# A change to a kernel

A Trainium2 kernel in raw Bass. Each change is traced through the code before it is run; then its result is given, and at the end why.

## The inputs

From the reference program:

~~~python
D_MODEL = 1024
BATCH = 1
SEQ = 512
DEPTH = 1
DEC_BATCH = 8
DEC_SEQ = 4
PAST_LEN = 1024
PAGE_SIZE = 128
HEAD_DIM = 64
CONV_CH = D_MODEL // 4
WINDOWS = (128, 512, 2048)
DILATIONS = (1, 4, 16)
N_DIL_GROUPS = len(WINDOWS)
HEADS_PER_GROUP = (D_MODEL - CONV_CH) // (N_DIL_GROUPS * HEAD_DIM)
N_ATTN_HEADS = N_DIL_GROUPS * HEADS_PER_GROUP
ATTN_WIDTH = N_ATTN_HEADS * HEAD_DIM
N_STEPS = WINDOWS[0] // DILATIONS[0]
N_KEYS = N_STEPS + 1
BLK = 128
CONV_K = 3
N_BUCKETS = 32
MAX_DISTANCE = WINDOWS[-1]
N_EXPERTS = 64
TOP_K = 8
N_ROUTE_GROUPS = 8
TOPK_GROUPS = 4
D_EXPERT = D_MODEL // 4
ROUTED_SCALE = 2.5
MOE_CHUNK = 512
RMS_EPS = 1e-6
N_PROJ = 3 * ATTN_WIDTH + 3 * CONV_CH
kernel_name = 'hymba_dilated_swa_shortconv_moe_step'
~~~

The reference program's inputs, by name, type and shape:

~~~text
x_prompt: float32 [1, 512, 1024]
x_sample: float32 [8, 4, 1024]
c_prompt: float32 [1, 1024]
c_sample: float32 [8, 1024]
cache_k_w128: float32 [1, 8, 128, 4, 64]
cache_v_w128: float32 [1, 8, 128, 4, 64]
cache_k_w512: float32 [1, 8, 512, 4, 64]
cache_v_w512: float32 [1, 8, 512, 4, 64]
cache_k_w2048: float32 [1, 8, 1024, 4, 64]
cache_v_w2048: float32 [1, 8, 1024, 4, 64]
state_conv: float32 [1, 8, 2, 256]
rel_bias: float32 [32, 12]
norm1_g: float32 [1, 1024]
norm2_g: float32 [1, 1024]
w_ada: float32 [1, 1024, 6144]
b_ada: float32 [1, 6144]
w_in: float32 [1, 1024, 3072]
q_norm_g: float32 [1, 64]
k_norm_g: float32 [1, 64]
conv_w: float32 [1, 3, 256]
w_o: float32 [1, 1024, 1024]
w_router: float32 [1, 1024, 64]
b_router: float32 [1, 64]
w_gate_e: float32 [1, 64, 1024, 256]
w_up_e: float32 [1, 64, 1024, 256]
w_down_e: float32 [1, 64, 256, 1024]
w_gate_s: float32 [1, 1024, 256]
w_up_s: float32 [1, 1024, 256]
w_down_s: float32 [1, 256, 1024]
~~~

## The kernel

This version passes the check below. Parts that the changes do not touch are left out, as marked.

~~~python
from contextlib import ExitStack
import numpy as np
import concourse.bass as bass
from concourse import mybir
F32 = mybir.dt.float32
BF16 = mybir.dt.bfloat16
I32 = mybir.dt.int32
ALU = mybir.AluOpType
ACT = mybir.ActivationFunctionType
AX = mybir.AxisListType.X
P = 128
D = 1024
KD = D // P
SEQ = 512
DIL = 4
PT_ = SEQ // DIL
B = 8
T = 4
NS = B * T
NTOK = SEQ + NS
TILES = 5
SAMPLE = 4
ORDER = [4, 0, 1, 2, 3]
G = 3
H = 4
DH = 64
GW = H * DH
AW = G * GW
CC = 256
NE = 64
FE = 256
NPROJ = 3 * AW + 3 * CC
WB = (128, 512, 1024)
DILS = (1, 4, 16)
STEPS = 128
NEG = -1.0e30
EPS = 1e-6
SEC = 6 * D
ADA_W = 256
ADA_N = SEC // ADA_W
ADA_1 = 2 * D // ADA_W
PJ_W = 384
WO_W = (384, 384, 256)
RING = 3
KB = 3
VB = 7
SLOT = KD * PJ_W
NVEC = 9
VL = 2 * P
KEYS = (128, 128, 64)
SEG = tuple(k + NS for k in KEYS)
SOFF = (0, SEG[0], SEG[0] + SEG[1])
SW = sum(SEG)
HROW = D + NE
TR = NTOK + P
ET = 2
MAXT = NE + NTOK * 8 // P + ET
def bucket(dist):
    if dist < 16:
        return dist
    large = 16 + int(np.float32(np.log(np.float32(dist) / np.float32(16))) / np.float32(np.log(2048 / 16))
                     * np.float32(16))
    return min(large, 31)
CST = {}
# ... lines 65 to 69 left out
CSTW = _off
def constants():
    c = np.zeros((P, CSTW), np.float32)
    def put(name, a):
        o, w = CST[name]
        c[:, o:o + w] = a
# ... lines 76 to 108 left out
    ohp = np.zeros((33, NVEC, VL), np.float32)
    for v in range(NVEC):
        for y in range(VL):
# ... lines 112 to 120 left out
            if ok:
                ohp[bucket(dist), v, y] = 1.0
            else:
                ohp[32, v, y] = NEG
    ohs = np.zeros((32, T, SW), np.float32)
    for t in range(T):
        for g in range(G):
            for l in range(KEYS[g]):
                j = (STEPS + t - l) if g == 0 else (KEYS[g] - l)
                if 0 <= j <= STEPS:
                    ohs[bucket(j * DILS[g]), t, SOFF[g] + l] = 1.0
            for n in range(NS):
                j = (t - n % T) if g == 0 else 0
                if j >= 0:
                    ohs[bucket(j), t, SOFF[g] + KEYS[g] + n] = 1.0
    sel = np.zeros((G * H, G, T, P), np.float32)
    for g in range(G):
        for h in range(H):
            for p in range(P):
                if p // NS == h:
                    sel[g * H + h, g, p % T, p] = 1.0
    return {"k_cst": c, "k_ohp": ohp.reshape(33, -1), "k_ohs": ohs.reshape(32, -1), "k_sel": sel.reshape(G * H, -1)}
KSEG = (((0, 0, 256), (1, 256, 384)), ((1, 0, 128), (2, 128, 384)))
def row_writes():
    out, total, sample_q = [], [0, 0, 0], 0
    for z in range(20):
        sample = ORDER[z % 5] == SAMPLE
        if z < 10:
            sample_q += 16 * sample
            out.append(("q", sample_q) if sample else (None, 0))
        else:
            total[z % 3] += 16 if sample else 32
            out.append((z % 3, total[z % 3]))
    return out, total
KN_OUT, KOUT = row_writes()
YB = (0, 1, 4, 5)
def ring_items():
    items = [("ada", i) for i in range(ADA_1)]
    slots = [i % RING for i in range(ADA_1)]
    chunks = NPROJ // PJ_W
    items += [("proj", 0)]
    slots += [0]
    for c in range(chunks):
        if c + 1 < chunks:
            items += [("proj", c + 1)]
            slots += [(c + 1) % 2]
        items += [("ada", ADA_1 + 2 * c), ("ada", ADA_1 + 2 * c + 1)]
        slots += [2, 2]
    items += [("wo", 0), ("wo", 1), ("wo", 2), ("sgate", 0), ("sup", 0), ("sdown", 0)]
    slots += [0, 1, 2, 0, 1, 2]
    return items, slots
def build(nc, a, out):
    (y_p, y_s, kp0, vp0, kp1, vp1, kp2, vp2, conv_p, ks0, vs0, ks1, vs1, ks2, vs2, conv_s) = out
# ... lines 174 to 176 left out
    mods_d = nc.dram_tensor("mods_d", [1 + B, SEC], F32, kind="Internal").ap()
    new_d = nc.dram_tensor("new_d", [3, NS, AW], F32, kind="Internal").ap()
    bias_d = nc.dram_tensor("bias_d", [G * H, NVEC * VL], F32, kind="Internal").ap()
    h2_d = nc.dram_tensor("h2_d", [TR, HROW], F32, kind="Internal").ap()
    y_d = nc.dram_tensor("y_d", [TR, D], F32, kind="Internal").ap()
# ... lines 182 to 188 left out
    with ExitStack() as ctx:
        mem = ctx.enter_context(nc.sbuf_tensor("mem", [P, 53100], F32))
        top = [0]
        def take(n):
            top[0] += n
            assert top[0] <= 53100, top[0]
            return top[0] - n
        def at(off, *dims, parts=P):
            n = int(np.prod(dims))
            v = mem[0:parts, off:off + n]
            if len(dims) == 2:
                v = v.rearrange("p (a b) -> p a b", a=dims[0])
            elif len(dims) == 3:
                v = v.rearrange("p (a b c) -> p a b c", a=dims[0], b=dims[1])
            return v
        def tensor(*dims, parts=P):
            return at(take(int(np.prod(dims))), *dims, parts=parts)
        def sem(name):
            return ctx.enter_context(nc.semaphore(name))
# ... lines 208 to 211 left out
        m_kn = take(5 * PJ_W)
        m_mod = take(4 * D)
        m_smp = take(7 * D)
        m_att = take(3072)
# ... lines 216 to 223 left out
        v_r = at(m_vr, TILES, AW)
        kn = [at(m_kn + PJ_W * i, PJ_W) for i in range(3)]
        sq = [at(m_kn + PJ_W * (3 + i), PJ_W) for i in range(2)]
        wt = [at(m_kn + PJ_W * i, PJ_W) for i in range(2)]
        m1 = [[at(m_mod + D * (2 * s + i), D) for i in range(2)] for s in range(2)]
        tb = [at(m_mod + NVEC * P * i, NVEC, P) for i in range(2)]
        ohp, ohs = at(m_smp, NVEC * VL, parts=33), at(m_smp + NVEC * VL, T * SW, parts=32)
        sel = at(m_smp + NVEC * VL + T * SW, G, T, P, parts=G * H)
        k_buf = [at(m_smp + D * i, D) for i in range(KB)]
        q_buf = [at(m_smp + D * (KB + i), D) for i in range(KB)]
        prod = at(m_smp + D * 2 * KB, D)
        v_buf = [at(m_smp + D * i, D) for i in range(VB)]
        m2 = [[at(m_smp + D * (3 * s + i), D) for i in range(3)] for s in range(2)]
        h_row = [at(m_att + D * i, D) for i in range(2)]
        junk = at(m_att + 2 * D, D)
        crow = at(m_att, D, parts=1 + B)
        csig = at(m_att + D, D, parts=1 + B)
        sc_t = [at(m_att + 768 * i, 768) for i in range(2)]
        pT_t = [at(m_att + 768 * (2 + i), 768) for i in range(2)]
        bv = at(m_qk, NVEC * VL, parts=G * H)
        bs = at(m_cv, T * SW, parts=G * H)
        upP = at(m_cv, 2, 2 + SEQ)
# ... lines 246 to 248 left out
        def const(name, parts=P, w=None):
            o, width = CST[name]
            return cst[0:parts, o:o + (w or width)]
        cT = tensor(KD * (1 + B))
        mrow = tensor(4, ADA_W, parts=1 + B)
# ... lines 254 to 265 left out
        spT = at(m_kn + 2 * PJ_W, 2 * G, P)
# ... lines 267 to 271 left out
        nmx, zs, rz = (small[:, 48 + 4 * i:50 + 4 * i] for i in range(3))
# ... lines 273 to 276 left out
        RW = TILES * NE
# ... lines 278 to 304 left out
        pb = [ctx.enter_context(nc.psum_tensor(f"pb{i}", [P, 512], F32)) for i in range(8)]
# ... lines 306 to 321 left out
        s_kq = [sem(f"s_kq{i}") for i in range(KB)]
        s_vb = [sem(f"s_vb{i}") for i in range(VB)]
        s_sco, s_snew, s_snT, s_sS, s_smx, s_sex, s_sP, s_sPTp, s_sPT, s_spv, s_sO = (sem(n) for n in (
            "s_sco", "s_snew", "s_snT", "s_sS", "s_smx", "s_sex", "s_sP", "s_sPTp", "s_sPT", "s_spv", "s_sO"))
        s_csx, s_csT, s_cso, s_conv = sem("s_csx"), sem("s_csT"), sem("s_cso"), sem("s_conv")
        s_tb = [sem(f"s_tb{i}") for i in range(2)]
        s_S, s_add, s_mx, s_ex, s_P, s_Tp, s_T, s_O, s_Oe = (sem(n) for n in (
            "s_S", "s_add", "s_mx", "s_ex", "s_P", "s_Tp", "s_T", "s_O", "s_Oe"))
        s_wo, s_wg, s_x1 = sem("s_wo"), sem("s_wg"), sem("s_x1")
        s_caches, s_newrows = sem("s_caches"), sem("s_newrows")
        s_ss2, s_var2, s_sd2, s_h2, s_h2p, s_h2T = (sem(n) for n in (
            "s_ss2", "s_var2", "s_sd2", "s_h2", "s_h2p", "s_h2T"))
        s_h2w = [sem(f"s_h2w{i}") for i in range(2)]
        s_yw = [sem(f"s_yw{i}") for i in range(2)]
        s_lg, s_rz, s_sc, s_su, s_sg, s_hs, s_sd_, s_ysh, s_M, s_G, s_gw, s_rank, s_ecol, s_eT, s_meta = (
            sem(n) for n in ("s_lg", "s_rz", "s_sc", "s_su", "s_sg", "s_hs", "s_sd_", "s_ysh", "s_M", "s_G", "s_gw",
                             "s_rank", "s_ecol", "s_eT", "s_meta"))
# ... lines 339 to 348 left out
        def scale_of(i):
            return {1: "norm1_g", 4: "norm2_g"}.get(ADA_W * i // D)
        def previous_in_slot(n):
            same = [m for m in range(n) if slots_of[m] == slots_of[n]]
            return same[-1] if same else None
        landed = []
        for n, (kind, i) in enumerate(items):
# ... lines 356 to 359 left out
        def ada_row(n, q):
            return ring[slots_of[n]][0:1 + B, KD * ADA_W + ADA_W * q:KD * ADA_W + ADA_W * (q + 1)]
# ... lines 362 to 368 left out
        def ring_uses(kind, i):
            return items.index((kind, i))
        def ada_after(c):
            return (1, 3) if c < 6 else (0, 1)
        def tok(j):
            return slice(P * j, P * j + (NS if j == SAMPLE else P))
        def nt(j):
            return NS if j == SAMPLE else P
        def sc_row(n):
            return n // B, n % B
        def evac_count(z):
            return (s_pjq, z + 1) if z < 20 else (s_pjv, z - 19) if z < 34 else (s_cmul, z - 33)
        @block.sync
        def _(eng):
            eng.dma_start(cst[:], a["k_cst"]).then_inc(s_cst, 16)
            eng.dma_start(crow[0:1, :], a["c_prompt"]).then_inc(s_in, 16)
            eng.dma_start(crow[1:1 + B, :], a["c_sample"]).then_inc(s_in, 16)
# ... lines 386 to 431 left out
            def weights(s, e, i):
                eng.wait_ge(s_up, ET * i + s + 1)
                for q, name in ((0, "w_gate_e"), (1, "w_up_e")):
                    eng.dma_start(wgu[s][:, q], a[name][0, bass.ds(e, 1)].rearrange("e (k p) f -> p (e k) f", p=P)
                                  ).then_inc(s_wgu[s], 16)
                eng.wait_ge(s_dn, 2 * (ET * i + s + 1))
                eng.dma_start(wdn[s], a["w_down_e"][0, bass.ds(e, 1)].rearrange("e (k p) n -> p (e k) n", p=P)
                              ).then_inc(s_wdn[s], 16)
# ... lines 440 to 454 left out
            for j, tt in enumerate(ORDER):
                eng.wait_ge(s_fin, j + 1)
                eng.dma_start(ys if tt == SAMPLE else yp[tt], yf[tt][0:nt(tt), :]).then_inc(s_yout, 16)
            eng.wait_ge(s_caches, 16 * len(copies))
            eng.wait_ge(s_newrows, 16 * 6)
            eng.wait_ge(s_yout, 16 * TILES)
        @block.gpsimd
        def _(eng):
            eng.memset(relb[:], 1.0).then_inc(s_ones, 1)
            eng.dma_start(ohp[:], a["k_ohp"]).then_inc(s_oh, 16)
            eng.dma_start(ohs[:], a["k_ohs"]).then_inc(s_oh, 16)
            eng.dma_start(sel[:], a["k_sel"].rearrange("q (g t p) -> q g t p", g=G, t=T)).then_inc(s_oh, 16)
            eng.wait_ge(s_ones, 1)
            eng.dma_start(relb[0:32, :], a["rel_bias"]).then_inc(s_oh, 16)
# ... lines 469 to 473 left out
            def mod_out(i):
                eng.wait_ge(s_mrow, i + 1)
                eng.dma_start(mods_d[:, ADA_W * i:ADA_W * (i + 1)], mrow[:, i % 4, :]).then_inc(s_modw[i % 4], 16)
            def bcast(dst, sec, sample):
                src = mods_d[1:1 + B, D * sec:D * (sec + 1)] if sample else mods_d[0:1, D * sec:D * (sec + 1)]
                if sample:
                    for t in range(T):
                        yield dst[t:NS:T, :], src
                else:
                    yield dst, src.to_broadcast([P, D])
# ... lines 484 to 487 left out
            for n in range(G * B):
                g, b = sc_row(n)
                if n >= KB:
                    eng.wait_ge(s_sco, n - KB + 1)
                w = KEYS[g]
                rows = k_cache[g][0, b].rearrange("(l r) h d -> l (r h d)", r=DILS[g])
                eng.dma_start(k_buf[n % KB][0:w, 0:(GW if g == 0 else D)], rows[0:w, 0:(GW if g == 0 else D)]
                              ).then_inc(s_kq[n % KB], 16)
                qsrc = new_d[0, T * b:T * (b + 1), GW * g:GW * (g + 1)].unsqueeze(0).to_broadcast([w, T, GW])
                eng.dma_start(q_buf[n % KB][0:w, :].rearrange("p (t n) -> p t n", t=T), qsrc).then_inc(s_kq[n % KB], 16)
                if n % 5 == 2 and n > 2:
                    mod_out(ADA_1 + 4 + 2 * (n // 5 - 1))
                    mod_out(ADA_1 + 5 + 2 * (n // 5 - 1))
            for i in range(ADA_N - 4, ADA_N):
                mod_out(i)
            eng.wait_ge(s_bvw, 16)
            eng.wait_ge(s_h, TILES)
            def bias_table(h):
                for g, v0, nv in ((0, 0, 7), (1, 7, 1), (2, 8, 1)):
                    src = bass.AP(tensor=bias_d.tensor, offset=((g * H + h) * NVEC + v0) * VL,
                                  ap=[[1, P], [VL, nv], [1, P]])
                    eng.dma_start(tb[h % 2][:, v0:v0 + nv, :], src).then_inc(s_tb[h % 2], 16)
            bias_table(0)
            bias_table(1)
            def values(n):
                g, b = sc_row(n)
                if n >= VB:
                    eng.wait_ge(s_spv, n - VB + 1)
                w = KEYS[g]
                rows = v_cache[g][0, b].rearrange("(l r) h d -> l (r h d)", r=DILS[g])
                eng.dma_start(v_buf[n % VB][0:w, 0:(GW if g == 0 else D)], rows[0:w, 0:(GW if g == 0 else D)]
                              ).then_inc(s_vb[n % VB], 16)
            eng.wait_ge(s_sco, G * B)
            for n in range(VB):
                values(n)
            eng.wait_ge(s_add, H)
            bias_table(2)
            for n in range(VB, 2 * VB):
                values(n)
            eng.wait_ge(s_add, 2 * H)
            bias_table(3)
            for n in range(2 * VB, G * B):
                values(n)
            eng.wait_ge(s_spv, G * B)
            for i in range(4):
                eng.wait_ge(s_modw[i], 16 * ((ADA_N - ADA_1) // 4))
            for s in (1, 0):
                for i, sec in ((0, 2), (1, 4), (2, 3)):
                    for dst, src in bcast(m2[s][i], sec, s == 1):
                        eng.dma_start(dst, src).then_inc(s_m2, 16)
            eng.dma_start(wr[:], a["w_router"].rearrange("z (k p) e -> p (z k) e", p=P)).then_inc(s_wr, 16)
            eng.wait_ge(s_add, 16)
            eng.memset(zero[:], 0.0).then_inc(s_zero, 1)
            eng.wait_ge(s_zero, 1)
# ... lines 542 to 557 left out
            def gather(s, t):
                eng.wait_ge(s_ix, gathers)
                eng.reg_add(gathers, gathers, 1)
                eng.wait_ge(s_meta, 1)
                eng.indirect_dma_start(out=xg[s][:], out_offset=None, in_=h2_d,
                                       in_offset=bass.IndirectOffsetOnAxis(ap=ix[s][:, 0:1], axis=0)
                                       ).then_inc(s_ga[s], 16)
# ... lines 565 to 587 left out
        def _(eng):
# ... lines 589 to 642 left out
            for c in range(8):
                for j, tt in enumerate(ORDER if c < 6 else range(3)):
# ... lines 645 to 666 left out
                    if z in early_copies:
                        eng.dma_start(*copies[early_copies.index(z)]).then_inc(s_caches, 16)
            eng.wait_ge(s_pjv, 10)
            for r in range(DIL):
                for g in range(G):
                    skip = max(0, SEQ - WB[g]) // DIL
                    dst = v_prompt[g].rearrange("z y (l r) h d -> (z y r) l (h d)", r=DIL)[r]
                    eng.dma_start(dst, v_r[skip:P, r, GW * g:GW * (g + 1)]).then_inc(s_vout, 16)
            eng.dma_start(new_d[2], v_r[0:NS, SAMPLE, :]).then_inc(s_vout, 16)
            eng.wait_ge(s_snew, 1)
# ... lines 677 to 687 left out
            for u in range(18):
                if u < len(copies) - len(early_copies):
                    eng.dma_start(*copies[len(early_copies) + u]).then_inc(s_caches, 16)
                if u < 16:
                    eng.wait_ge(s_mx, u + 1)
                    i = u % 2
                    eng.activation(sc_t[i][:], sc_t[i][:], ACT.Exp, bias=nmx[:, i:i + 1],
# ... lines 695 to 702 left out
                if u == 1:
                    eng.wait_ge(s_sPTp, 1)
                    eng.activation(spT[:, 0:2, :], pb[7][:, 0:256].rearrange("p (a b) -> p a b", a=2), ACT.Copy)
                    eng.activation(spT[0:64, 2, :], pb[7][0:64, 256:384], ACT.Copy).then_inc(s_sPT, 1)
                if u == 2:
                    eng.wait_ge(s_sPTp, 2)
                    eng.activation(spT[0:NS, 3:6, :], pb[7][0:NS, 0:384].rearrange("p (a b) -> p a b", a=3),
                                   ACT.Copy).then_inc(s_sPT, 1)
                if 1 <= u <= 16:
                    i = (u - 1) % 2
                    if u == 1:
                        eng.wait_ge(s_cout, 32)
                    eng.wait_ge(s_Tp, 2 * u - 1)
                    if u >= 3:
                        eng.wait_ge(s_O, u - 2)
                    eng.activation(pT_t[i][:, 0:512], pb[4][:, :], ACT.Copy).then_inc(s_T, 1)
                    eng.wait_ge(s_Tp, 2 * u)
                    eng.activation(pT_t[i][:, 512:768], pb[5][:, 0:256], ACT.Copy).then_inc(s_T, 1)
            eng.wait_ge(s_spv, G * B)
            for hh in range(2):
                o = pb[7][DH * hh:DH * (hh + 1), 0:384].rearrange("p (q s n) -> p s q n", q=6, s=2)[:, hh]
                eng.activation(catT[DH * hh:DH * (hh + 1), 0:6, SEQ:NTOK], o, ACT.Copy).then_inc(s_sO, 1)
            for i in range(3):
                eng.wait_ge(s_kout[i], KOUT[i])
            eng.wait_ge(s_vout, 16 * (DIL * G + 1))
            for kv, dsts in ((1, k_sample), (2, v_sample)):
                for g in range(G):
                    eng.dma_start(dsts[g][0, :, WB[g] - T:, :, :].rearrange("b t h d -> b t (h d)"),
                                  new_d[kv].rearrange("(b t) n -> b t n", t=T)[:, :, GW * g:GW * (g + 1)]
                                  ).then_inc(s_newrows, 16)
            for j, tt in enumerate(ORDER):
# ... lines 734 to 741 left out
            def sigmoid(j):
                tt = ORDER[j]
                eng.wait_ge(s_lg, j + 1)
                eng.activation(r_sc[0:nt(tt), NE * tt:NE * (tt + 1)], pb[4 + j % 2][0:nt(tt), 0:NE], ACT.Sigmoid
                               ).then_inc(s_sc, 1)
# ... lines 747 to 772 left out
            def x_evac(s, t):
                eng.wait_ge(s_tp, 2 * t + 1)
                eng.activation(xT[s][:, 0:4, :], pb[4][:, :].rearrange("p (k n) -> p k n", k=4), ACT.Copy
                               ).then_inc(s_xa, 1)
# ... lines 777 to 793 left out
        def _(eng):
            ident, flip = const("ident"), const("flip")
            def turn(dst, src, parts):
                return eng.transpose(dst, src, ident[0:parts, 0:parts])
            def ring_in(n):
                eng.wait_ge(s_ring[slots_of[n]], landed[n])
# ... lines 800 to 806 left out
            def ada(i):
                n = ring_uses("ada", i)
                ring_in(n)
                w = ring[slots_of[n]][:, 0:KD * ADA_W].rearrange("p (k n) -> p k n", k=KD)
                if i >= 2:
                    eng.wait_ge(s_mrow, i - 1)
                for k in range(KD):
                    q = 32 * (k % 4)
                    mm = eng.matmul(pb[4 + i % 2][q:q + 1 + B, 0:ADA_W], lhsT=cT[:, 9 * k:9 * k + 9], rhs=w[:, k, :],
                                    start=(k < 4), stop=(k >= KD - 4))
                    if k >= KD - 4:
                        mm.then_inc(s_ada, 1)
            def to_tokens(i):
                eng.wait_ge(s_mrow, i + 1)
                if i >= 2:
                    eng.wait_ge(s_m1, i - 1)
                each = const("each", parts=1 + B)
                eng.matmul(pb[6 + i % 2][:, 0:ADA_W], lhsT=each[:, 0:P], rhs=mrow[:, i % 4, :], start=True, stop=True)
                eng.matmul(pb[6 + i % 2][0:NS, ADA_W:2 * ADA_W], lhsT=each[:, P:P + NS], rhs=mrow[:, i % 4, :],
                           start=True, stop=True).then_inc(s_each, 1)
            eng.wait_ge(s_smallT, 2)
            for i in range(ADA_1):
# ... lines 829 to 902 left out
            for h in (0, 2, 1, 3):
                for g in range(G):
                    hb, q = DH * (h % 2), 2 * g + h // 2
                    c0 = 2 * NS * g + NS * (h // 2)
                    mm = eng.matmul(pb[6 + h % 2][0:NS, c0:c0 + NS], lhsT=kT[hb:hb + DH, q, SEQ:NTOK],
                                    rhs=qT[hb:hb + DH, q, SEQ:NTOK], start=True, stop=True)
            mm.then_inc(s_snew, 1)
            eng.wait_ge(s_csx, 2)
# ... lines 911 to 915 left out
            for g in range(G):
                turn(pb[7][:, SOFF[g]:SOFF[g] + KEYS[g]], st[0:KEYS[g], g, :], KEYS[g])
                last = turn(pb[7][:, SOFF[g] + KEYS[g]:SOFF[g] + SEG[g]], stn[:, g, :], NS)
            last.then_inc(s_sS, 1)
            eng.wait_ge(s_cmul, 2)
            eng.wait_ge(s_cso, 1)
            for u in range(18):
                if u < 16:
                    h, r = u // 4, u % 4
                    hb, q = DH * (h % 2), h // 2
                    lo, hi = pb[2 * (u % 2)], pb[2 * (u % 2) + 1]
                    if u >= 2:
                        eng.wait_ge(s_add, u - 1)
                    eng.matmul(lo[:, :], lhsT=qT[hb:hb + DH, q, tok(r)], rhs=kT[hb:hb + DH, q, 0:SEQ],
                               start=True, stop=True)
                    for g in (1, 2):
                        mm = eng.matmul(hi[:, P * (g - 1):P * g], lhsT=qT[hb:hb + DH, 2 * g + q, tok(r)],
                                        rhs=kT[hb:hb + DH, 2 * g + q, tok(r)], start=True, stop=True)
                    mm.then_inc(s_S, 1)
                if u >= 2:
                    h, r = (u - 2) // 4, (u - 2) % 4
# ... lines 937 to 943 left out
                    for g in (1, 2):
                        mm = eng.matmul(pb[6][hb:hb + DH, P * g:P * (g + 1)],
                                        lhsT=v_r[:, r, GW * g + DH * h:GW * g + DH * (h + 1)],
                                        rhs=pt[:, P * (3 + g):P * (4 + g)], start=True, stop=True)
                    mm.then_inc(s_O, 1)
                if u == 1:
                    eng.wait_ge(s_sP, 1)
                    for g in range(G):
                        last = turn(pb[7][0:KEYS[g], P * g:P * (g + 1)], sp[:, SOFF[g]:SOFF[g] + KEYS[g]], P)
                    last.then_inc(s_sPTp, 1)
                if u == 2:
                    eng.wait_ge(s_sPT, 1)
                    for g in range(G):
                        last = turn(pb[7][0:NS, P * g:P * (g + 1)], sp[:, SOFF[g] + KEYS[g]:SOFF[g] + SEG[g]], P)
                    last.then_inc(s_sPTp, 1)
                if u == 3:
                    eng.wait_ge(s_sPT, 2)
                    for g in range(G):
                        for hp in range(2):
                            q = 2 * g + hp
                            eng.matmul(pb[7][:, 64 * q:64 * (q + 1)], lhsT=v_r[0:NS, SAMPLE, P * q:P * (q + 1)],
                                       rhs=spT[0:NS, 3 + g, 64 * hp:64 * (hp + 1)], start=(q == 0), stop=False,
                                       skip_group_check=True)
                if 3 <= u < 15:
                    for n in range(2 * (u - 3), 2 * (u - 2)):
                        g, b = sc_row(n)
                        w = KEYS[g]
                        eng.wait_ge(s_vb[n % VB], 16 * (n // VB + 1))
                        for hp in range(2):
                            q = 2 * g + hp
                            o = pb[7][:, 64 * q:64 * (q + 1)].rearrange("p (s n) -> p s n", s=2)
                            pr = spT[0:w, g, 64 * hp:64 * (hp + 1)].rearrange("p (s n) -> p s n", s=2)
                            if g == 0:
                                mm = eng.matmul(o[:, :, T * b:T * (b + 1)], lhsT=v_buf[n % VB][0:w, P * hp:P * (hp + 1)],
                                                rhs=pr[:, :, T * b:T * (b + 1)], start=False, stop=(n == 23),
                                                skip_group_check=True)
                            else:
                                for t in range(T):
                                    mm = eng.matmul(o[:, :, T * b + t:T * b + t + 1],
                                                    lhsT=v_buf[n % VB][0:w, GW * t + P * hp:GW * t + P * (hp + 1)],
                                                    rhs=pr[:, :, T * b + t:T * b + t + 1], start=False, stop=(n == 23),
                                                    skip_group_check=True)
                        mm.then_inc(s_spv, 1)
                if 1 <= u <= 16:
                    eng.wait_ge(s_P, u)
                    if u >= 2:
                        eng.wait_ge(s_T, 2 * (u - 1))
                    for m in range(6):
                        mm = eng.matmul((pb[4][:, P * m:P * (m + 1)] if m < 4 else pb[5][:, P * (m - 4):P * (m - 3)]),
                                        lhsT=sc_t[(u - 1) % 2][:, P * m:P * (m + 1)], rhs=flip, start=True, stop=True)
                        if m in (3, 5):
                            mm.then_inc(s_Tp, 1)
            eng.wait_ge(s_Oe, 16)
            eng.wait_ge(s_sO, 2)
            eng.wait_ge(s_conv, 4)
            eng.wait_ge(s_add, 16)
            for o in range(3):
                n = ring_uses("wo", o)
                ring_in(n)
# ... lines 1003 to 1012 left out
            def router(j):
                tt = ORDER[j]
                eng.wait_ge(s_h2T, 2 * j + 2)
                if j >= 2:
                    eng.wait_ge(s_sc, j - 1)
                for k in range(KD):
                    mm = eng.matmul(pb[4 + j % 2][0:nt(tt), 0:NE], lhsT=h2T[:, k, tok(tt)], rhs=wr[:, k, :],
                                    start=(k == 0), stop=(k == KD - 1))
                mm.then_inc(s_lg, 1)
# ... lines 1022 to 1039 left out
            def ranks():
                eng.wait_ge(s_M, 1)
                eng.wait_ge(s_hs, 1)
                for k in range(TILES):
                    for j in range(k + 1):
                        eng.matmul(pb[3][:, NE * k:NE * (k + 1)], lhsT=upper if j == k else ones,
                                   rhs=r_m[:, NE * j:NE * (j + 1)], start=(j == 0), stop=(j == k))
                for j in range(TILES):
                    mm = eng.matmul(pb[3][:, RW:RW + NE], lhsT=ones, rhs=r_m[:, NE * j:NE * (j + 1)],
                                    start=(j == 0), stop=(j == TILES - 1))
                mm.then_inc(s_rank, 1)
# ... lines 1051 to 1073 left out
            def shared_down(u):
                tt, half = ORDER[u // 2], u % 2
                if u >= 4:
                    eng.wait_ge(s_ysh, u - 3)
                for f in range(2):
                    mm = eng.matmul(pb[YB[u % 4]][0:nt(tt), :], lhsT=hs[:, f, tok(tt)], rhs=wd[:, f, 512 * half:512 * half + 512],
                                    start=(f == 0), stop=(f == 1))
                mm.then_inc(s_sd_, 1)
            eng.wait_ge(s_meta, 1)
            groups = eng.value_load(meta[0:1, P:P + 1], min_val=1, max_val=P // ET - 1)
            def slots(s, t):
                eng.wait_ge(s_oneh, t + 1)
                for k in range(TILES):
                    mm = eng.matmul(pb[6][:, 0:3], lhsT=oneh[s][:, k, :], rhs=slotb[:, 3 * k:3 * k + 3],
                                    start=(k == 0), stop=(k == TILES - 1))
                mm.then_inc(s_im, 1)
# ... lines 1090 to 1097 left out
            def x_turn(s, t, uses):
                eng.wait_ge(s_ga[s], 16 * uses)
                for k in range(KD):
                    mm = turn(pb[4 + k // 4][:, P * (k % 4):P * (k % 4 + 1)], xg[s][:, P * k:P * (k + 1)], P)
                    if k % 4 == 3:
                        mm.then_inc(s_tp, 1)
# ... lines 1104 to 1129 left out
        def _(eng):
            links = [0]
            def link(ins):
                links[0] += 1
                ins.then_inc(s_link, 1)
                eng.wait_ge(s_link, links[0])
# ... lines 1136 to 1245 left out
            for i in range(3):
                eng.wait_ge(s_kout[i], KOUT[i])
            def convolve(m):
                w3 = t19[:, m, 16:19]
                link(eng.tensor_scalar(cp, upP[:, m, 0:SEQ], w3[:, 0:1], None, ALU.mult))
                link(eng.tensor_scalar(cs_, upS[:, m, :, 0:T], w3[:, 0:1], None, ALU.mult))
                for jj in (1, 2):
                    link(eng.scalar_tensor_tensor(out=cp, in0=upP[:, m, jj:jj + SEQ], scalar=w3[:, jj:jj + 1],
                                                  in1=cp, op0=ALU.mult, op1=ALU.add))
                    link(eng.scalar_tensor_tensor(out=cs_, in0=upS[:, m, :, jj:jj + T], scalar=w3[:, jj:jj + 1],
                                                  in1=cs_, op0=ALU.mult, op1=ALU.add))
                eng.tensor_tensor(catT[:, 6 + m, 0:SEQ].rearrange("p (r l) -> p r l", r=DIL),
                                  cp.rearrange("p (l r) -> p r l", r=DIL),
                                  gT[:, m, 0:SEQ].rearrange("p (r l) -> p r l", r=DIL), ALU.mult).then_inc(s_conv, 1)
                eng.tensor_tensor(catT[:, 6 + m, SEQ:NTOK], cs_.rearrange("p b t -> p (b t)"), gT[:, m, SEQ:NTOK],
                                  ALU.mult).then_inc(s_conv, 1)
                eng.wait_ge(s_conv, 2 * m + 2)
            eng.wait_ge(s_sS, 1)
            link(eng.tensor_tensor(sp[:], pb[7][:, 0:SW], ts[:], ALU.add))
            eng.tensor_reduce(snm, sp[:], AX, ALU.max, negate=True).then_inc(s_smx, 1)
            eng.wait_ge(s_sex, 1)
            link(eng.reciprocal(srz, szs))
            eng.tensor_scalar(sp[:], sp[:], srz, None, ALU.mult).then_inc(s_sP, 1)
            def norm(u):
                i = u % 2
                eng.wait_ge(s_ex, u + 1)
                link(eng.reciprocal(rz[:, i:i + 1], zs[:, i:i + 1]))
                eng.tensor_scalar(sc_t[i][:], sc_t[i][:], rz[:, i:i + 1], None, ALU.mult).then_inc(s_P, 1)
            for u in range(16):
                h, r, i = u // 4, u % 4, u % 2
                lo, hi = pb[2 * i], pb[2 * i + 1]
                eng.wait_ge(s_S, u + 1)
                if u >= 2:
                    eng.wait_ge(s_Tp, 2 * u - 2)
                if r == 0:
                    eng.wait_ge(s_tb[h % 2], 48 * (h // 2 + 1))
                tab = tb[h % 2]
                eng.tensor_tensor(sc_t[i][:, 0:512].rearrange("p (a b) -> p a b", a=4),
                                  lo[:, :].rearrange("p (a b) -> p a b", a=4), tab[:, 3 - r:7 - r, :], ALU.add)
                eng.tensor_tensor(sc_t[i][:, 512:768].rearrange("p (a b) -> p a b", a=2),
                                  hi[:, 0:256].rearrange("p (a b) -> p a b", a=2), tab[:, 7:9, :], ALU.add
                                  ).then_inc(s_add, 1)
                if u:
                    norm(u - 1)
                if u in (4, 6):
                    convolve(u // 2 - 2)
                eng.wait_ge(s_add, u + 1)
                eng.tensor_reduce(nmx[:, i:i + 1], sc_t[i][:], AX, ALU.max, negate=True).then_inc(s_mx, 1)
            norm(15)
            def inverse_rms(j):
                tt = ORDER[j]
                n = nt(tt)
                eng.wait_ge(s_ss2, j + 1)
                eng.tensor_scalar(ss2[0:n, tt:tt + 1], ss2[0:n, tt:tt + 1], 1.0 / D, EPS, ALU.mult, ALU.add
                                  ).then_inc(s_var2, 1)
                eng.wait_ge(s_sd2, j + 1)
                link(eng.reciprocal(rs2[0:n, tt:tt + 1], rs2[0:n, tt:tt + 1]))
            def second_norm(j):
                tt = ORDER[j]
                n, s = nt(tt), int(tt == SAMPLE)
                if j >= 2:
                    eng.wait_ge(s_h2p, 2 * j - 2)
                    eng.wait_ge(s_h2w[j % 2], 16 * (j // 2))
                link(eng.scalar_tensor_tensor(out=h2_row[j % 2][0:n, :], in0=x_t[0:n, tt, :], scalar=rs2[0:n, tt:tt + 1],
                                              in1=m2[s][1][0:n, :], op0=ALU.mult, op1=ALU.mult))
                eng.tensor_tensor(h2_row[j % 2][0:n, :], h2_row[j % 2][0:n, :], m2[s][2][0:n, :], ALU.add
                                  ).then_inc(s_h2, 1)
# ... lines 1313 to 1335 left out
            def r3(v):
                return v.rearrange("p (k n) -> p k n", k=TILES)
# ... lines 1338 to 1346 left out
            def r4(v):
                return v.rearrange("p (k g h) -> p k g h", k=TILES, g=8)
# ... lines 1349 to 1366 left out
            def shared_mul(f):
                eng.wait_ge(s_su, 2 * f + 2)
                eng.wait_ge(s_sg, f + 1)
                eng.tensor_tensor(hs[:, f, 0:SEQ], pb[4 * f + 1][:, :], sg[:, f, 0:SEQ], ALU.mult)
                eng.tensor_tensor(hs[:, f, SEQ:NTOK], pb[4 * f + 3][:, 0:NS], sg[:, f, SEQ:NTOK], ALU.mult
                                  ).then_inc(s_hs, 1)
# ... lines 1373 to 1404 left out
            def one_hot(s, t):
                e = eng.value_load(meta[0:1, bass.ds(t, 1)], min_val=0, max_val=NE - 1)
                for k in range(TILES):
                    last = eng.tensor_scalar(oneh[s][:, k, :], const("iota"), r_pos[:, bass.ds(e + NE * k, 1)],
                                             const("negt")[:, bass.ds(t, 1)], ALU.subtract, ALU.is_equal)
                last.then_inc(s_oneh, 1)
            def rows(s, t):
                eng.wait_ge(s_im, t + 1)
                link_rows(eng.tensor_scalar(imt[:, 0:1], pb[6][:, 2:3], const("negdummy"), const("dummy"), ALU.mult,
                                            ALU.add), 2 * t + 1)
                link_rows(eng.tensor_tensor(imt[:, 1:2], imt[:, 0:1], pb[6][:, 0:1], ALU.add), 2 * t + 2)
                eng.tensor_tensor(ix[s], imt[:, 1:2], pb[6][:, 1:2], ALU.add).then_inc(s_ix, 1)
            def link_rows(ins, count):
                ins.then_inc(s_lrow, 1)
                eng.wait_ge(s_lrow, count)
            def x_evac(s, t, uses):
                eng.wait_ge(s_tp, 2 * t + 2)
                eng.tensor_copy(xT[s][:, 4:8, :], pb[5][:, :].rearrange("p (k n) -> p k n", k=4)).then_inc(s_xd, 1)
                e = eng.value_load(meta[0:1, bass.ds(t, 1)], min_val=0, max_val=NE - 1)
                eng.wait_ge(s_ga[s], 16 * uses)
                if not isinstance(t, int):
                    eng.wait_ge(s_ya, t)
                eng.tensor_copy(gcol[s], xg[s][:, bass.ds(e + D, 1)]).then_inc(s_gc, 1)
# ... lines 1428 to 1459 left out
_OUTS = ([(1, SEQ, D), (B, T, D)] + [(1, 1, min(w, SEQ), H, DH) for w in (128, 128, 512, 512, 2048, 2048)]
         + [(1, 1, 2, CC)] + [(1, B, min(w, 1024), H, DH) for w in (128, 128, 512, 512, 2048, 2048)]
         + [(1, B, 2, CC)])
def kernel(**inputs):
# ... lines 1464 to 1470 left out
    for n, x in arrays.items():
        feeds[f"in_{n}"] = x
        aps[n] = nc.dram_tensor(f"in_{n}", x.shape, mybir.dt.from_np(x.dtype), kind="ExternalInput").ap()
    outs = [nc.dram_tensor(f"out_{i}", s, F32, kind="ExternalOutput").ap() for i, s in enumerate(_OUTS)]
# ... lines 1475 to 1478 left out
~~~

## The check

Each version is built for the chip and then run in the instruction-level simulator with its race detector on. The run must end, and the outputs must be finite and agree with the reference within bounds. A version can fail by a data race, a semaphore race, a deadlock, NaN or inf, wrong values, a read of memory that it has not written, or a refusal by the build. The simulator fills memory that was never written with NaN and refuses most reads of bytes that still belong to an earlier tile.

## Change 1, to the kernel above

~~~diff
--- before.py
+++ after.py
@@ -139,7 +139,13 @@
             for p in range(P):
                 if p // NS == h:
                     sel[g * H + h, g, p % T, p] = 1.0
-    return {"k_cst": c, "k_ohp": ohp.reshape(33, -1), "k_ohs": ohs.reshape(32, -1), "k_sel": sel.reshape(G * H, -1)}
+    vm = np.zeros((P, GW + B * 2 * T), np.float32)
+    for p in range(P):
+        t, h, b = p // NS, p % NS // B, p % B
+        vm[p, DH * h:DH * (h + 1)] = 1.0
+        for s_ in range(2):
+            vm[p, GW + b * 2 * T + s_ * T + t] = 1.0
+    return {"k_vm": vm, "k_cst": c, "k_ohp": ohp.reshape(33, -1), "k_ohs": ohs.reshape(32, -1), "k_sel": sel.reshape(G * H, -1)}
 KSEG = (((0, 0, 256), (1, 256, 384)), ((1, 0, 128), (2, 128, 384)))
 def row_writes():
     out, total, sample_q = [], [0, 0, 0], 0
@@ -153,6 +159,14 @@
             out.append((z % 3, total[z % 3]))
     return out, total
 KN_OUT, KOUT = row_writes()
+WIDE = [(g, b) for g in (1, 2) for b in range(B)]
+VUNITS = [WIDE[0]]
+for _k in range(B):
+    VUNITS += [(0, _k), WIDE[_k + 1]]
+VUNITS += WIDE[B + 1:]
+SPV = []
+for _g, _b in VUNITS:
+    SPV.append((SPV[-1] if SPV else 0) + (T if _g else 1))
 YB = (0, 1, 4, 5)
 def ring_items():
     items = [("ada", i) for i in range(ADA_1)]
@@ -227,6 +241,9 @@
         wt = [at(m_kn + PJ_W * i, PJ_W) for i in range(2)]
         m1 = [[at(m_mod + D * (2 * s + i), D) for i in range(2)] for s in range(2)]
         tb = [at(m_mod + NVEC * P * i, NVEC, P) for i in range(2)]
+        vm = at(m_mod + 2 * NVEC * P, GW + B * 2 * T)
+        headmask, fold = vm[:, 0:GW], vm[:, GW:].rearrange("p (b s t) -> p b s t", b=B, s=2)
+        vmul = [at(m_mod + 2 * NVEC * P + GW + B * 2 * T + GW * i, GW) for i in range(2)]
         ohp, ohs = at(m_smp, NVEC * VL, parts=33), at(m_smp + NVEC * VL, T * SW, parts=32)
         sel = at(m_smp + NVEC * VL + T * SW, G, T, P, parts=G * H)
         k_buf = [at(m_smp + D * i, D) for i in range(KB)]
@@ -329,6 +346,7 @@
             "s_S", "s_add", "s_mx", "s_ex", "s_P", "s_Tp", "s_T", "s_O", "s_Oe"))
         s_wo, s_wg, s_x1 = sem("s_wo"), sem("s_wg"), sem("s_x1")
         s_caches, s_newrows = sem("s_caches"), sem("s_newrows")
+        s_vm, s_mask, s_fold = sem("s_vm"), sem("s_mask"), sem("s_fold")
         s_ss2, s_var2, s_sd2, s_h2, s_h2p, s_h2T = (sem(n) for n in (
             "s_ss2", "s_var2", "s_sd2", "s_h2", "s_h2p", "s_h2T"))
         s_h2w = [sem(f"s_h2w{i}") for i in range(2)]
@@ -502,6 +520,7 @@
                 mod_out(i)
             eng.wait_ge(s_bvw, 16)
             eng.wait_ge(s_h, TILES)
+            eng.dma_start(vm, a["k_vm"]).then_inc(s_vm, 16)
             def bias_table(h):
                 for g, v0, nv in ((0, 0, 7), (1, 7, 1), (2, 8, 1)):
                     src = bass.AP(tensor=bias_d.tensor, offset=((g * H + h) * NVEC + v0) * VL,
@@ -510,9 +529,9 @@
             bias_table(0)
             bias_table(1)
             def values(n):
-                g, b = sc_row(n)
+                g, b = VUNITS[n]
                 if n >= VB:
-                    eng.wait_ge(s_spv, n - VB + 1)
+                    eng.wait_ge(s_spv, SPV[n - VB])
                 w = KEYS[g]
                 rows = v_cache[g][0, b].rearrange("(l r) h d -> l (r h d)", r=DILS[g])
                 eng.dma_start(v_buf[n % VB][0:w, 0:(GW if g == 0 else D)], rows[0:w, 0:(GW if g == 0 else D)]
@@ -528,7 +547,7 @@
             bias_table(3)
             for n in range(2 * VB, G * B):
                 values(n)
-            eng.wait_ge(s_spv, G * B)
+            eng.wait_ge(s_spv, SPV[-1])
             for i in range(4):
                 eng.wait_ge(s_modw[i], 16 * ((ADA_N - ADA_1) // 4))
             for s in (1, 0):
@@ -718,7 +737,7 @@
                     eng.activation(pT_t[i][:, 0:512], pb[4][:, :], ACT.Copy).then_inc(s_T, 1)
                     eng.wait_ge(s_Tp, 2 * u)
                     eng.activation(pT_t[i][:, 512:768], pb[5][:, 0:256], ACT.Copy).then_inc(s_T, 1)
-            eng.wait_ge(s_spv, G * B)
+            eng.wait_ge(s_fold, len(WIDE))
             for hh in range(2):
                 o = pb[7][DH * hh:DH * (hh + 1), 0:384].rearrange("p (q s n) -> p s q n", q=6, s=2)[:, hh]
                 eng.activation(catT[DH * hh:DH * (hh + 1), 0:6, SEQ:NTOK], o, ACT.Copy).then_inc(s_sO, 1)
@@ -919,13 +938,36 @@
             last.then_inc(s_sS, 1)
             eng.wait_ge(s_cmul, 2)
             eng.wait_ge(s_cso, 1)
+            def wide_values(m):
+                g, b = WIDE[m]
+                n = VUNITS.index(WIDE[m])
+                eng.wait_ge(s_vb[n % VB], 16 * (n // VB + 1))
+                if m >= 2:
+                    eng.wait_ge(s_mask, m - 1)
+                for t in range(T):
+                    pr = spT[0:KEYS[g], g, :].rearrange("p (x t) -> p t x", t=T)[:, t]
+                    eng.matmul(pb[2 * (m % 2) + 1][NS * t:NS * (t + 1), GW:2 * GW], lhsT=pr,
+                               rhs=v_buf[n % VB][0:KEYS[g], GW * t:GW * (t + 1)], start=True, stop=True
+                               ).then_inc(s_spv, 1)
+            def fold_values(m):
+                g, b = WIDE[m]
+                eng.wait_ge(s_mask, m + 1)
+                for hp in range(2):
+                    q = 2 * g + hp
+                    o = pb[7][:, 64 * q:64 * (q + 1)].rearrange("p (s n) -> p s n", s=2)
+                    mm = eng.matmul(o[:, :, T * b:T * (b + 1)], lhsT=vmul[m % 2][:, P * hp:P * (hp + 1)],
+                                    rhs=fold[:, b], start=False, stop=(m == len(WIDE) - 1), skip_group_check=True)
+                mm.then_inc(s_fold, 1)
             for u in range(18):
+                if u >= 2:
+                    eng.wait_ge(s_add, u - 1)
+                    if u == 2:
+                        eng.wait_ge(s_sPT, 1)
+                    wide_values(u - 2)
                 if u < 16:
                     h, r = u // 4, u % 4
                     hb, q = DH * (h % 2), h // 2
                     lo, hi = pb[2 * (u % 2)], pb[2 * (u % 2) + 1]
-                    if u >= 2:
-                        eng.wait_ge(s_add, u - 1)
                     eng.matmul(lo[:, :], lhsT=qT[hb:hb + DH, q, tok(r)], rhs=kT[hb:hb + DH, q, 0:SEQ],
                                start=True, stop=True)
                     for g in (1, 2):
@@ -964,26 +1006,18 @@
                             eng.matmul(pb[7][:, 64 * q:64 * (q + 1)], lhsT=v_r[0:NS, SAMPLE, P * q:P * (q + 1)],
                                        rhs=spT[0:NS, 3 + g, 64 * hp:64 * (hp + 1)], start=(q == 0), stop=False,
                                        skip_group_check=True)
-                if 3 <= u < 15:
-                    for n in range(2 * (u - 3), 2 * (u - 2)):
-                        g, b = sc_row(n)
-                        w = KEYS[g]
-                        eng.wait_ge(s_vb[n % VB], 16 * (n // VB + 1))
-                        for hp in range(2):
-                            q = 2 * g + hp
-                            o = pb[7][:, 64 * q:64 * (q + 1)].rearrange("p (s n) -> p s n", s=2)
-                            pr = spT[0:w, g, 64 * hp:64 * (hp + 1)].rearrange("p (s n) -> p s n", s=2)
-                            if g == 0:
-                                mm = eng.matmul(o[:, :, T * b:T * (b + 1)], lhsT=v_buf[n % VB][0:w, P * hp:P * (hp + 1)],
-                                                rhs=pr[:, :, T * b:T * (b + 1)], start=False, stop=(n == 23),
-                                                skip_group_check=True)
-                            else:
-                                for t in range(T):
-                                    mm = eng.matmul(o[:, :, T * b + t:T * b + t + 1],
-                                                    lhsT=v_buf[n % VB][0:w, GW * t + P * hp:GW * t + P * (hp + 1)],
-                                                    rhs=pr[:, :, T * b + t:T * b + t + 1], start=False, stop=(n == 23),
-                                                    skip_group_check=True)
-                        mm.then_inc(s_spv, 1)
+                if 3 <= u < 3 + B:
+                    b = u - 3
+                    n = VUNITS.index((0, b))
+                    eng.wait_ge(s_vb[n % VB], 16 * (n // VB + 1))
+                    for hp in range(2):
+                        o = pb[7][:, 64 * hp:64 * (hp + 1)].rearrange("p (s n) -> p s n", s=2)
+                        pr = spT[0:KEYS[0], 0, 64 * hp:64 * (hp + 1)].rearrange("p (s n) -> p s n", s=2)
+                        mm = eng.matmul(o[:, :, T * b:T * (b + 1)], lhsT=v_buf[n % VB][0:KEYS[0], P * hp:P * (hp + 1)],
+                                        rhs=pr[:, :, T * b:T * (b + 1)], start=False, stop=False, skip_group_check=True)
+                    mm.then_inc(s_spv, 1)
+                if u >= 3:
+                    fold_values(u - 3)
                 if 1 <= u <= 16:
                     eng.wait_ge(s_P, u)
                     if u >= 2:
@@ -993,6 +1027,7 @@
                                         lhsT=sc_t[(u - 1) % 2][:, P * m:P * (m + 1)], rhs=flip, start=True, stop=True)
                         if m in (3, 5):
                             mm.then_inc(s_Tp, 1)
+            fold_values(len(WIDE) - 1)
             eng.wait_ge(s_Oe, 16)
             eng.wait_ge(s_sO, 2)
             eng.wait_ge(s_conv, 4)
@@ -1271,27 +1306,37 @@
                 eng.wait_ge(s_ex, u + 1)
                 link(eng.reciprocal(rz[:, i:i + 1], zs[:, i:i + 1]))
                 eng.tensor_scalar(sc_t[i][:], sc_t[i][:], rz[:, i:i + 1], None, ALU.mult).then_inc(s_P, 1)
-            for u in range(16):
-                h, r, i = u // 4, u % 4, u % 2
-                lo, hi = pb[2 * i], pb[2 * i + 1]
-                eng.wait_ge(s_S, u + 1)
+            def mask(m):
+                if m >= 2:
+                    eng.wait_ge(s_fold, m - 1)
+                eng.tensor_tensor(vmul[m % 2], pb[2 * (m % 2) + 1][:, GW:2 * GW], headmask, ALU.mult).then_inc(s_mask, 1)
+            eng.wait_ge(s_vm, 16)
+            for u in range(18):
                 if u >= 2:
-                    eng.wait_ge(s_Tp, 2 * u - 2)
-                if r == 0:
-                    eng.wait_ge(s_tb[h % 2], 48 * (h // 2 + 1))
-                tab = tb[h % 2]
-                eng.tensor_tensor(sc_t[i][:, 0:512].rearrange("p (a b) -> p a b", a=4),
-                                  lo[:, :].rearrange("p (a b) -> p a b", a=4), tab[:, 3 - r:7 - r, :], ALU.add)
-                eng.tensor_tensor(sc_t[i][:, 512:768].rearrange("p (a b) -> p a b", a=2),
-                                  hi[:, 0:256].rearrange("p (a b) -> p a b", a=2), tab[:, 7:9, :], ALU.add
-                                  ).then_inc(s_add, 1)
-                if u:
+                    eng.wait_ge(s_spv, SPV[VUNITS.index(WIDE[u - 2])])
+                if u < 16:
+                    h, r, i = u // 4, u % 4, u % 2
+                    lo, hi = pb[2 * i], pb[2 * i + 1]
+                    eng.wait_ge(s_S, u + 1)
+                    if u >= 2:
+                        eng.wait_ge(s_Tp, 2 * u - 2)
+                    if r == 0:
+                        eng.wait_ge(s_tb[h % 2], 48 * (h // 2 + 1))
+                    tab = tb[h % 2]
+                    eng.tensor_tensor(sc_t[i][:, 0:512].rearrange("p (a b) -> p a b", a=4),
+                                      lo[:, :].rearrange("p (a b) -> p a b", a=4), tab[:, 3 - r:7 - r, :], ALU.add)
+                    eng.tensor_tensor(sc_t[i][:, 512:768].rearrange("p (a b) -> p a b", a=2),
+                                      hi[:, 0:256].rearrange("p (a b) -> p a b", a=2), tab[:, 7:9, :], ALU.add
+                                      ).then_inc(s_add, 1)
+                if 1 <= u <= 16:
                     norm(u - 1)
-                if u in (4, 6):
-                    convolve(u // 2 - 2)
-                eng.wait_ge(s_add, u + 1)
-                eng.tensor_reduce(nmx[:, i:i + 1], sc_t[i][:], AX, ALU.max, negate=True).then_inc(s_mx, 1)
-            norm(15)
+                if u in (9, 11):
+                    convolve(u // 2 - 4)
+                if u < 16:
+                    eng.wait_ge(s_add, u + 1)
+                    eng.tensor_reduce(nmx[:, i:i + 1], sc_t[i][:], AX, ALU.max, negate=True).then_inc(s_mx, 1)
+                if u >= 2:
+                    mask(u - 2)
             def inverse_rms(j):
                 tt = ORDER[j]
                 n = nt(tt)
~~~

### Trace

1. The diff, hunk by hunk.
 - `constants` gains `k_vm`, [128, 320]: a head mask of 256 columns and a fold table of 64.
 - `WIDE`, `VUNITS` and `SPV` define a new unit order and cumulative `s_spv` counts.
 - `vm`, `headmask`, `fold` and `vmul` are placed in `m_mod` from offset 2*NVEC*P.
 - New semaphores `s_vm`, `s_mask`, `s_fold`.
 - gpsimd: a DMA of `vm`; `values` takes its units from `VUNITS` and waits on `SPV[n - VB]`; the wait before `m2` becomes `SPV[-1]`.
 - Scalar: the wait before the `catT` copy becomes `s_fold` >= 16.
 - Tensor: `wide_values` writes banks 1 and 3, columns 256:512; `fold_values` accumulates into bank 7; group 0 runs at u = 3..10; `s_add` moves to the top of each trip.
 - Vector: `mask`, a loop of 18 trips with a wait on `s_spv`, and `convolve` moved to u = 9 and 11.

2. Space. `vm` starts at 2304 floats in `m_mod` and takes 256 + 64 = 320; `vmul` takes 512, ending at 3136, inside the 4096 of `take(4 * D)`. `tb` ends at 2304. The earlier user of the bytes is `m1`, and the `vm` DMA follows `eng.wait_ge(s_h, TILES)`, as the bias tables do. No overlap is visible.

3. Does the index arithmetic give the right sums? `sel` places sample row p at h = p // 32, t = p % 4, so p = 32h + 4b + t. `rearrange("p (x t) -> p t x", t=T)[:, t]` picks x = 8h + b, 32 columns. Output row is 32t + 8h + b. `vm` decodes t = p // 32, h = p % 32 // 8, b = p % 8, which agrees. `headmask` keeps head h's 64 columns, and `fold[:, b]` sums rows of that b and t into both s halves; the scalar copy reads half hh from partitions of head 2hp + hh. The values are correct.

4. Operand legality. Output partitions 0, 32, 64, 96 of 32 rows match the column tile starts of the Trainium skill's TensorE page, and `ada` already writes at such starts. `mask` has one PSUM input and one SBUF input, starting at the same partition. The output o of [128, 2, 4] matches the `fold[:, b]` shape.

5. Bank 1 and bank 3 are now shared by scores and wide values. Could vector reads meet tensor writes? At trip u the tensor queue waits `s_add` >= u-1, so the vector adds of trip u-2 are finished, and for m >= 2 it waits `s_mask` >= m-1, so mask(m-2) is finished. The vector add of trip u waits `s_S` >= u+1, after both writes of trip u; mask(u-2) comes later on that queue. At u = 16 and 17 only wide values write, and `s_spv` orders them. `start=True` clears bits, not data, and each of these is a single matmul. No collision.

6. Bank 7: the new-row matmuls at u = 3 begin with `start=(q == 0)`, before group 0 and `fold_values(0)` of the same trip. Everything afterwards accumulates with start False. Scalar waits `s_fold` >= 16, and the group 0 matmuls precede the last folds in the queue. Closed.

7. Does the loop deadlock? Vector u = 2 needs `s_spv` >= `SPV[0]` = 4; tensor u = 2 supplies it after `s_add` 1 and `s_sPT` 1, and scalar gives the latter in its u = 1 after `s_sPTp` from tensor u = 1. Vector u = 3 needs `SPV[2]` = 9. Tensor u = 3 issues wide 1 (count 8), its scores, the earlier unit's output, then group 0 b = 0 (count 9), and `fold_values(0)` needs mask(0) from vector u = 2. Nothing printed there, up to `fold_values(0)`, waits on vector u = 3. At the end, wide 15 needs `s_mask` 14 from vector u = 15. No cycle.

8. Is the `SPV` table the order in which the increments arrive? `VUNITS` is W0, (0,0), W1, (0,1), W2, (0,2), W3, ...; `SPV` is 4, 5, 9, 10, 14, 15, 19, ... On tensor, `wide_values(u - 2)` stands at the top of trip u and `if 3 <= u < 3 + B` comes later in the same trip. The queue order is W0 (u=2), W1, (0,0) (u=3), W2, (0,1) (u=4), W3, (0,2) (u=5). Counts after each are 4, 8, 9, 13, 14, 18, 19. The wide entries agree; each group 0 entry does not. `SPV[3]` = 10, meant as "(0,1) is done", is reached by W2's first matmul, t = 0.

9. Does another wait hide this? For n = 8, `SPV[1]` = 5 guards `v_buf[1]`. Before it gpsimd waits `s_add` >= 4; vector's add of u = 3 comes after `s_spv` >= 9, so (0,0) is finished. That trip is safe.

10. For n = 10, `values` waits `s_spv` >= 10 and writes `v_buf[3]`, all 1024 columns on 128 partitions, with W5. Its previous holder is `VUNITS[3]` = (0,1), read as `v_buf[n % VB][0:KEYS[0], P * hp:P * (hp + 1)]` by tensor in trip u = 4. The waits gpsimd has passed are `s_add` >= 4 (vector u = 3) and `s_spv` 4, 5, 9 and 10. Count 10 comes from W2's t = 0 matmul at the top of trip 4. Three more wide matmuls, the scores and the output matmuls then stand before (0,1). The DMA write may start while those reads are still to come, and nothing orders the two.

11. The same gap recurs at n = 12: `SPV[5]` = 15 is met by W3's first matmul, while (0,2) in `v_buf[5]` is read later. The counts come from one engine in order, so the semaphore itself is not ambiguous; the wait is simply one unit too low.

12. Remaining places. `convolve` at 9 // 2 - 4 = 0 and 11 // 2 - 4 = 1 still gives `s_conv` 4. mask(m) reuses `vmul` after `s_fold` >= m-1. `s_spv` 72 covers every buffer before `m2` is written. How `kernel` feeds `k_vm` lies in left-out lines.

13. Weighing: the arithmetic, the banks and the progress of the loop hold. The unordered pair on `v_buf[3]`, a DMA write against matmul reads, follows from the printed order on any schedule, so a race detector should report it. Stale or overwritten values would be only a consequence. The forecast is a data race.

Verdict before the run: it fails with a data race (chance of passing: 5 in 100).

### Result

The version failed with a data race.

~~~text
RaceCondition: Single-core race (core 0)
READ(mem) without proper synchronization with prior op WRITE(mem) that updates s_vb3 to 32, but this READ only waited on s_vb3 >= 16. The prior op is SDMA packets on SWDGE queue 0 (qPoolDynamic) engines 0,1,2,3,4,5,6,7,8,9,10,11,12,13,14,15 (#92 on engine 0).
Prior Instruction I-467 :  PL DMACopy wait:S[s_spv]>=10 out=[dt.float32@mem_set+33024:[[53100, 128], [1, 1024]]] in=[dt.float32@in_cache_v_w512_set+655360:[[1024, 128], [1, 1024]]] queue=qPoolDynamic mode=Copy oob_is_err=True cce_op=AluOpType.bypass single_packet=False ant_dge_precooked=False  update:S[s_vb3]+=16
Current Instruction I-2241 :  PE Matmult wait:S[s_vb3]>=16 out=[dt.float32@pb7_set+4:[[512, 128], [32, 2], [1, 4]]] in=[dt.float32@mem_set+24708:[[53100, 128], [32, 2], [1, 4]], dt.float32@mem_set+33024:[[53100, 128], [1, 128]]] start_tensor_calc=False stop_tensor_calc=False tile_size=(128, 128) tile_position=(0, 0) 
~~~

## Trying a fix

Step 10 found this pair: I-467 loads W5 after `s_spv` >= 10, while I-2241 reads `v_buf[3]` for (0,1) after `s_vb3` >= 16. Steps 8 and 11 give its repeats. `VUNITS` must list units in tensor order, which corrects every `SPV` entry at once.

~~~diff
--- before.py
+++ after.py
@@ -163,5 +163,5 @@
 VUNITS = [WIDE[0]]
 for _k in range(B):
-    VUNITS += [(0, _k), WIDE[_k + 1]]
+    VUNITS += [WIDE[_k + 1], (0, _k)]
 VUNITS += WIDE[B + 1:]
 SPV = []
~~~

The counts become 4, 8, 9, 13, 14, 18, 19, matching the tensor queue, so each `values(n)` waits for the last read of its buffer. The list keeps 24 units and ends at 72. Units 7 to 13 load after `s_add` 4 and unit 14, (0,6), is first needed in trip 9, so no cycle appears. The remaining risk is left-out code that reuses the bytes of `vm` or `vmul` before the last fold; it weighs moderately. Chance of passing: 83 in 100.

The patched version passed the check.

The run confirms the cause; the patched version was not run on a chip. The patch cures the fault by correcting the table itself, and adds no wait. It keeps every part of the change and gives up only the order in which values were loaded, group 0 ahead of the next wide unit. The forecast's fear for `vm` or `vmul` rested on left-out lines, and the check reported no such fault. The try's "must" is too strong: `VUNITS` could keep its load order if `SPV` took each unit's count from the tensor order, though that form was not run.

## Why change 1 failed

The rule, from the code: `values(n)` may refill `v_buf[n % VB]` only when `s_spv` has counted past the slot's last reader, so the entry it waits on must be no lower than the count after that reader in the order tensor issues its work, unless another wait covers the read. In the original kernel `n - VB + 1` matched issue order. A chip could be harmed: the refill may land before the read, and nothing orders the DMA against the matmul. A wrong value on a chip is not shown.

The trace in hindsight. Steps 8 and 10 decided it, and their finding holds. One false statement, in step 8: "The wide entries agree". `SPV` gives W1 as 9 and W2 as 14, whereas the counts after those units are 8 and 13; W1 to W8 are each listed one too high, and W0 and W9 onward agree. Too high is harmless for `v_buf` reuse, so the finding stands. Besides n = 12 of step 11, the same gap stands at n = 18, 20 and 22, where (0,5), (0,6) and (0,7) are the holders. The message names none of these; the same reordering removes them all. The pass of the patched version also bears out the bank checks of steps 5 and 6 in the simulator. Step 7 traced the old counts, such as 9 for vector u = 3 where the patched table gives 8, so its result for the failed version rests on the printed order.

To carry over. When a table of cumulative semaphore counts guards buffer reuse, recompute it from the order in which the consuming engine issues its increments, and compare every entry with it. An entry that is too low lets the refill race unless another wait covers the read, as `s_add` does for n = 8; one that is too high only waits longer, as long as the count can still be reached.
